# A change to a kernel

A Trainium2 kernel in raw Bass. Each change is traced through the code before it is run; then its result is given, and at the end why.

## The inputs

From the reference program:

~~~python
D_MODEL = 1024
BATCH = 1
SEQ = 256
DEPTH = 1
MIX_WIDTH = D_MODEL
FNET_WIDTH = MIX_WIDTH // 2
FNET_GROUPS = 4
FNET_GROUP_DIM = FNET_WIDTH // FNET_GROUPS
HEAD_DIM = 64
N_Q_HEADS = (MIX_WIDTH - FNET_WIDTH) // HEAD_DIM
N_KV_HEADS = 2
GQA_GROUP = N_Q_HEADS // N_KV_HEADS
ATTN_WIDTH = N_Q_HEADS * HEAD_DIM
KV_WIDTH = N_KV_HEADS * HEAD_DIM
IN_WIDTH = FNET_WIDTH + ATTN_WIDTH + 2 * KV_WIDTH
D_FF = 2752
GRID_W = 64
AXIS_DIM = HEAD_DIM // 2
ROPE_THETA = 10000.0
Q_BLOCK = 128
EPS = 1e-6
DEPTH_2 = 2
N_A = DEPTH_2 // 2
N_B = DEPTH_2 - N_A
CONV_W = 3
N_HEADS = 8
HEAD_DIM_2 = D_MODEL // N_HEADS
BLOCK = 256
TOPK = 3
Q_CHUNK = 32
ROT_DIM = HEAD_DIM_2 // 4
ROPE_THETA_2 = 500000.0
MEM_LEN = 256
MEM_HEADS = 4
MEM_HEAD_DIM = D_MODEL // MEM_HEADS
D_FF_2 = ((8 * D_MODEL + 3 * 256 - 1) // (3 * 256)) * 256
_drawn_inputs = setup_inputs
def setup_inputs(seed=0):
    out = dict(first_inputs(seed))
    for name, value in second_inputs(seed + 1).items():
        if name != "x":
            out[name + "_2"] = value
    return out
def setup_inputs(seed=0):
    import zlib
    import numpy as np
    out = dict(_drawn_inputs(seed))
    spreads = {}
    factors = {'fnet_b': 2.73,
     'q_norm': 8.0,
     'k_norm': 8.0,
     'norm_mem_2': 8.0,
     'norm_memkv_2': 8.0,
     'norm_ffn_2': 3.566,
     'norm_final_2': 2.799,
     'kv_norm_2': 8.0}
    for name, (base, spread) in spreads.items():
        noise = np.random.default_rng([zlib.crc32(name.encode()), seed]).standard_normal(out[name].shape)
        drawn = base * np.exp(spread * noise) if base else spread * noise
        out[name] = __import__('jax').numpy.asarray(drawn.astype(out[name].dtype))
    for name, factor in factors.items():
        out[name] = (out[name] * factor).astype(out[name].dtype)
    return out
~~~

## The kernel

This version passes the check below. Parts that the changes do not touch are left out, as marked.

~~~python
from contextlib import ExitStack
import numpy as np
import concourse.bass as bass
from concourse import mybir
F32 = mybir.dt.float32
F32R = mybir.dt.float32r
I32 = mybir.dt.int32
ALU = mybir.AluOpType
ACT = mybir.ActivationFunctionType
AX = mybir.AxisListType
P = 128
S = 256
D = 1024
KB = D // P
KP = KB // 2
NT = S // P
TILE = 16
RING = 3
FF = 22
LAST = 2752 % P
EPS = 1e-6
GQ_DIM, MEM_DIM, MOBA_DIM = 64, 256, 128
GQ_HEADS = 10
MEM0 = [("v", 0), ("q", 0), ("q", 1), ("q", 2), ("q", 3), ("v", 1), ("v", 2), ("v", 3)]
MOBA = [("k", 0), ("k", 1), ("v", 0), ("q", 0), ("q", 1), ("k", 2), ("q", 2), ("v", 1), ("k", 3), ("q", 3), ("v", 2), ("v", 3),
# ... lines 26 to 28 left out
PARTS = {"gqa": GQA, "mem0": MEM0, "moba": MOBA, "mem1": MEM1}
# ... lines 30 to 57 left out
PAIR, ROT, EMPTIED = {}, {}, {}
_r, _emptied = 0, {}
for _name, _pairs in PAIRS:
    if _name not in ADD:
        ROT[_name] = _r
    for _j, _p in enumerate(_pairs):
# ... lines 64 to 67 left out
        else:
            _r += 1
            _emptied[_p] = ("drained", _r)
AHEAD = {"gqa": 1, "mem0": 4, "moba": 5, "mem1": 3}
PIECES = {
    "gqa": {0: ([(1, 0, 3)], [(1, 3, 6)]), 1: ([], [(1, 6, 8), (2, 0, 1)]), 2: ([], [(2, 1, 4)]), 3: ([], [(2, 4, 7)]),
# ... lines 74 to 76 left out
    "moba": {0: ([(5, 0, 8)], [(6, 0, 8)]), 1: ([], [(7, 0, 8)]), 2: ([], [(8, 0, 8)]), 3: ([], [(9, 0, 8), (10, 0, 6)]),
             4: ([], [(10, 6, 8), (11, 0, 5)]), 5: ([], [(11, 5, 8), (12, 0, 5)]), 6: ([], [(12, 5, 8), (13, 0, 4)]),
             7: ([], [(13, 4, 8)])},
# ... lines 80 to 86 stand in the diff
           ("fnet_b", 4), ("q_norm", 1), ("k_norm", 1)]
CONSTS = [("head_ones", 2), ("ident", P), ("axial_cos", S), ("axial_sin", S), ("causal", P), ("inv_freq", 1)]
# ... lines 89 to 97 left out
FCOL, NF = columns(FOURIER)
SUMS = ["x0", "mem", "mix", "ffn2", "mix0", "mem0", "ffn0", "mix1", "mem1", "ffn1", "final"]
SUM = {n: i for i, n in enumerate(SUMS)}
FOLDED = [n for n in SUMS if n not in ("mix0", "final")]
FOLD = {n: i for i, n in enumerate(FOLDED)}
OPERANDS = ["x0", "memkv0", "mix", "ffn2", "mix0", "mem0", "ffn0", "memkv1", "kv", "mix1", "mem1", "ffn1"]
OPERAND = {n: i for i, n in enumerate(OPERANDS)}
GQ_UNITS = [(b, half) for b in range(4) for half in range(2)]
UNITS = {"gqa": 8, "mem0": 4, "moba": 8, "mem1": 4}
UNIT0 = {"gqa": 0, "mem0": 8, "moba": 12, "mem1": 20}
SCALE = {"gqa": GQ_DIM ** -0.5, "mem0": MEM_DIM ** -0.5, "moba": MOBA_DIM ** -0.5, "mem1": MEM_DIM ** -0.5}
# ... lines 109 to 114 left out
HALVES_SWAPPED = [(i + 16) % 32 for i in range(32)]
# ... lines 116 to 118 left out
def program(nc, weights, x_t, mem_t, vectors, consts, fourier, fnet_w, positions, out_t):
    ctx = ExitStack()
    with ctx:
        def sb(name, shape, dt=F32):
            return ctx.enter_context(nc.sbuf_tensor(name, shape, dt))
        def sem(name):
            return ctx.enter_context(nc.semaphore(name))
# ... lines 126 to 128 left out
        work = sb("work", [P, KB, S])
# ... lines 130 to 132 left out
        q_t = sb("q_t", [P, KB, S])
        k_t = sb("k_t", [P, KB, S])
# ... lines 135 to 140 left out
        m_cos = sb("m_cos", [32, S])
        m_sin = sb("m_sin", [32, S])
        pos = m_cos[:].bitcast(I32)
        r_x = sb("r_x", [P, S])
        r_m = sb("r_m", [P, S])
        r_1 = sb("r_1", [P, S])
        r_2 = sb("r_2", [P, S])
        diag = sb("diag", [P, NT, P])
        scratch = sb("scratch", [P, 8, S])
        rest_s = [sb(f"rest{i}", [P, 2, S]) for i in range(3)]
        small = sb("small", [P, 2, 4, NT])
        root = sb("root", [P, 3, 2 * GQ_HEADS])
# ... lines 153 to 158 stand in the diff
        probs_t = [scratch[:, 4 + 2 * i:6 + 2 * i, :] for i in range(2)]
        conv_s = [scratch[:, 0:2, :], scratch[:, 2:4, :]]
        tap_s = scratch[:, 4:6, :]
        mem = k_t[:]
        gv_t, gk_t, f_w = q_t[:, 4, :], q_t[:, 5, :], q_t[:, 6:8, :].rearrange("p a (b d) -> p (a b) d", d=P)
# ... lines 164 to 166 left out
        bank = ctx.enter_context(nc.psum_tensor("bank", [P, 8, 2 * S], F32))
        acc = [bank[:, 4 + i, :].rearrange("p (a s) -> p a s", a=2) for i in range(4)]
        stat = acc[3]
# ... lines 170 to 180 left out
        def both(t, n=2, rows=P):
            return t.rearrange("p (o s) -> p o s", o=1).to_broadcast([rows, n, S])
        def rows_of(tile, k0, k1):
            return tile.rearrange("p (m k) c -> p m k c", m=2)[:, :, k0:k1, :]
        def pair(b):
            return slice(2 * b, 2 * b + 2)
        landed = [sem(f"weights_landed{i}") for i in range(RING)]
        start_landed = [sem(f"start_landed{i}") for i in range(KP + 2 * (RING - 1))]
        start_hi, start_lo = sem("start_hi"), sem("start_lo")
        x_landed = [sem(f"x_landed{b}") for b in range(KP)]
        vec_landed, mem_landed, const_landed = sem("vec_landed"), sem("mem_landed"), sem("const_landed")
        fourier_landed = sem("fourier_landed")
        ones_set, pads_set = sem("ones_set"), sem("pads_set")
        weight_hi, weight_lo = sem("weight_hi"), sem("weight_lo")
        tile_done = sem("tile_done")
        rest_copied, drained = sem("rest_copied"), sem("drained")
        acc_done = sem("acc_done")
        gated, whole, h_rounded, h_split = sem("gated"), sem("whole"), sem("h_rounded"), sem("h_split")
        added = sem("added")
        rounded, split_done = sem("rounded"), sem("split_done")
        squared, folded, summed = sem("squared"), sem("folded"), sem("summed")
        factor, spread, spread_taken = sem("factor"), sem("spread"), sem("spread_taken")
        linked = sem("linked")
        trig_ready, trig_done = sem("trig_ready"), sem("trig_done")
        qk_squared, qk_sum, qk_root, qk_spread, qk_normed, qk_done = (
            sem(n) for n in ("qk_squared", "qk_sum", "qk_root", "qk_spread", "qk_normed", "qk_done"))
        v_turned, v_copied = sem("v_turned"), sem("v_copied")
        f_feat, f_feat_copied, f_seq, f_seq_copied, f_out, f_rounded, f_split = (
            sem(n) for n in ("f_feat", "f_feat_copied", "f_seq", "f_seq_copied", "f_out", "f_rounded", "f_split"))
        a_scores, a_max, a_exp, a_probs, a_turned, a_turned_copied, a_out, a_rounded, a_split = (
            sem(n) for n in ("a_scores", "a_max", "a_exp", "a_probs", "a_turned", "a_turned_copied", "a_out",
                             "a_rounded", "a_split"))
# ... lines 213 to 220 stand in the diff
        FOURIER_DMAS = 4 * 16
        def landings(t):
# ... lines 223 to 227 left out
        def plan(kind):
            units = []
            for n in range(UNITS[kind]):
                if kind == "gqa":
                    b, half = GQ_UNITS[n]
                    rows = slice(half * GQ_DIM, (half + 1) * GQ_DIM)
                    units.append(dict(q=[q_t[rows, b, :]], k=[gk_t[rows, :]], v=[v_s[:, :, 0:P]],
                                      rows=rows, blocks=(4 + b, 5 + b), causal=False))
                elif kind == "moba":
                    units.append(dict(q=[q_t[:, n, :]], k=[k_t[:, n, :]], v=[v_s[:, :, n * P:(n + 1) * P]],
                                      rows=slice(0, P), blocks=(n, n + 1), causal=True, v_tile=MOBA.index(("v", n // 2))))
                else:
                    parts = PARTS[kind]
                    units.append(dict(q=[q_t[:, 2 * n + i, :] for i in range(2)],
                                      k=[k_t[:, 2 * n + i, :] for i in range(2)],
                                      v=[v_s[:, :, (2 * n + i) * P:(2 * n + i + 1) * P] for i in range(2)],
                                      rows=slice(0, P), blocks=(2 * n, 2 * n + 2), causal=False,
# ... lines 245 to 252 stand in the diff
        @block.sync
        def _(sp):
            for b in range(KP):
                sp.dma_start(rows_of(raw[0][:], 2 * b, 2 * b + 2), rows_of(weights[0], 2 * b, 2 * b + 2)).then_inc(start_landed[b], 16)
                sp.dma_start(x[:, pair(b), :], x_t[:, pair(b), :]).then_inc(x_landed[b], 16)
# ... lines 258 to 276 left out
            sp.dma_start(mem, mem_t).then_inc(mem_landed, 16)
# ... lines 278 to 288 left out
            sp.wait_ge(a_scores, UNIT0["mem0"] + UNITS["mem0"])
            sp.dma_start(mem, mem_t).then_inc(mem_landed, 16)
            tiles(FIRST["gu2"] + 4, FIRST["down2"])
            down_tiles(2)
            tiles(FIRST["moba"], FIRST["down3"])
            down_tiles(3)
            for b in range(KP):
                sp.wait_ge(out_ready, b + 1)
                sp.dma_start(out_t[:, pair(b), :], work[:, pair(b), :]).then_inc(stored, 16)
            sp.wait_ge(stored, 16 * KP)
        @block.gpsimd
        def _(pool):
# ... lines 301 to 315 stand in the diff
                    for k in (2 * p, 2 * p + 1):
                        pool.tensor_scalar(x[:, k, :], x[:, k, :], v("final_norm", k), None, ALU.mult).then_inc(x_scaled, 1)
                    pool.wait_ge(x_scaled, 3 * p + 2)
                    pool.tensor_tensor(x[:, pair(p), :], x[:, pair(p), :], both(r_1[:]), ALU.mult).then_inc(x_scaled, 1)
                    pool.wait_ge(tap_whole, 2 * (p + 1))
                    pool.tensor_tensor(tap_s, tap_s, both(r_x[:]), ALU.mult).then_inc(tap_scaled, 1)
            for i, name in enumerate(FOLDED):
                for b in (1, 2):
                    pool.wait_ge(squared, KP * SUM[name] + b + 1)
                    if b > 1:
                        pool.wait_ge(folded, 2 * i + 1)
# ... lines 327 to 334 stand in the diff
                return pe.matmul(out, hi, a.rearrange("p a s -> p (a s)"), start=first, stop=False, skip_group_check=True)
            def with_rest(out, lo, a, last):
                return pe.matmul(out[:, S:2 * S], lo, a[:, 0, :], start=False, stop=last, skip_group_check=True)
            def square_tile(t, out, a, ready=None, beside={}, in_parts=False, ks=(0, KB), ms=2, cuts=()):
# ... lines 339 to 384 left out
            def sums(name, ks=None):
                pe.wait_ge(ones_set, 2)
                if SUM[name]:
                    pe.wait_ge(spread_taken, SUM[name])
                cols = 2 if name == "mix0" else 1
                at = acc[0] if name == "final" else stat
                blocks = [0, 1, 6, 7] if name in FOLD else list(range(KB))
                if name in FOLD:
                    pe.wait_ge(folded, 2 * (FOLD[name] + 1))
                for k in blocks[slice(*ks) if ks else slice(None)]:
                    if name not in FOLD and k % 2 == 0 or k == 6:
                        pe.wait_ge(squared, KP * SUM[name] + k // 2 + 1)
                    for n in range(NT):
                        mm = pe.matmul(at[:, 0, cols * n:cols * (n + 1)], work[:, k, n * P:(n + 1) * P],
                                       weigh[:, k, 0:cols], start=k == 0 and n == 0, stop=k == KB - 1, skip_group_check=True)
                if not ks or ks[1] == len(blocks):
                    mm.then_inc(summed, 1)
            def spread_diagonal(count, half, at=stat):
                pe.wait_ge(factor, count)
                for t in range(NT):
                    mm = pe.matmul(at[:, half, t * P:(t + 1) * P], ones[:], diag[:, t, :], start=True, stop=True)
                mm.then_inc(spread, 1)
            def spread_factor(name):
                spread_diagonal(SUM[name] + (2 if SUM[name] > SUM["mix0"] else 1), 1, acc[0] if name == "final" else stat)
            def norm(name, start=False):
                if start:
                    return {1: {7: lambda: sums(name)}, 2: {5: lambda: spread_factor(name)}}
                return {1: {1: lambda: sums(name), 7: lambda: spread_factor(name)}}
            def gate_up(n, name):
                phase = f"gu{n}"
                t0 = FIRST[phase]
                for j in range(FF):
# ... lines 417 to 421 left out
                    elif in_parts:
                        ready = lambda k: {0: [(start_lo, KP - 1 + j)], KB // 2: [(weight_lo, j + 1)]}.get(k, [])
                    square_tile(t0 + j, banks_for(phase, j), xn, ready=ready, in_parts=in_parts,
                                beside=norm(name, n == 0).get(j, {}), ms=1 if j == FF - 1 and n < 2 else 2,
                                cuts=((2, 4, 6) if j == 0 else (4,)) if in_parts else (6,) if j == 0 else ())
            def down(n_ffn, norm_name, beside={}):
# ... lines 428 to 443 left out
                def pass_begins(d):
                    if d:
                        pe.wait_ge(spread_taken, SUM[norm_name] + 1)
# ... lines 447 to 472 left out
            def part(kind, j, ks=(0, KB), **more):
                what = PARTS[kind][j][0]
# ... lines 475 to 480 left out
                    value_tile(t, out, src, ks=ks, beside=more.get("beside", {}))
                else:
                    square_tile(t, out, src, ks=ks, **more)
            def attention(kind):
                u0, units = UNIT0[kind], plan(kind)
                def pieces(n, i):
                    for j, k0, k1 in PIECES[kind].get(n, ([], []))[i]:
                        part(kind, j, ks=(k0, k1))
                def scores(*ns):
                    for n in ns:
                        u, a = u0 + n, units[n]
                        if u >= 2:
                            pe.wait_ge(a_exp, u - 1)
# ... lines 494 to 504 stand in the diff
                        keys = (t + 1) * P if units[ns[0]]["causal"] else S
                        for i in range(len(units[ns[0]]["q"])):
                            for n in ns:
                                a = units[n]
                                mm = pe.matmul(acc[(u0 + n) % 2][:, t, 0:keys], a["q"][i][:, t * P:(t + 1) * P],
                                               a["k"][i][:, 0:keys], start=i == 0, stop=i == len(a["q"]) - 1)
                    mm.then_inc(a_scores, len(ns))
                for j in range(AHEAD[kind]):
                    if PAIR[kind, j] == C:
                        pe.wait_ge(drained, ROT[kind] + j + 1)
                paired = kind == "gqa"
# ... lines 516 to 520 left out
                for n, a in enumerate(units):
# ... lines 522 to 536 left out
                    if "v_tile" in a:
                        pe.wait_ge(drained, ROT[kind] + a["v_tile"] + 1)
# ... lines 539 to 571 left out
            def feature_sums(g):
                pe.wait_ge(drained, ROT["w_in"] + 4 + g // 2)
# ... lines 574 to 578 left out
            for j in range(5):
                square_tile(FIRST["w_in"] + j, banks_for("w_in", j), xn, ready=operand("mix") if j == 0 else None,
                            beside={**norm("mix"), 3: {5: head_sums}, 4: {4: head_factors}}.get(j, {}))
# ... lines 582 to 587 left out
            for g in range(4):
# ... lines 589 to 598 left out
                part("gqa", 0, ks=((2, 3), (3, 4), (4, 6), (6, 8))[g])
# ... lines 600 to 604 left out
                pe.matmul(acc[3][:, 1, :], f_w[:, g, :], probs_t[g % 2][:, 0, :], start=True, stop=True).then_inc(f_out, 1)
            attention("gqa")
            residual("w_out", lambda k: [(f_split, 4)] if k == 0 else [(a_split, UNIT0["gqa"] + 2 * (k - 3))] if k >= 4 else [])
            gate_up(1, "ffn2")
            down(1, "ffn2")
            for j in range(COUNT["conv_in"]):
                square_tile(FIRST["conv_in"] + j, banks_for("conv_in", j), xn, ready=operand("mix0") if j == 0 else None,
                            beside={1: {5: lambda: spread_factor("mix0")}, 2: {5: lambda: spread_diagonal(SUM["mix0"] + 2, 0)}}.get(j, {}))
                if j == 0:
                    sums("mix0")
            residual("conv_out", lambda k: [(y_split, k // 2 + 1)])
            def memory_attention(layer):
                kind = f"mem{layer}"
                first = PARTS[kind].index(("q", 0))
                for j in range(AHEAD[kind]):
                    part(kind, j, **(dict(ready=operand(kind)) if j == first else {}), beside=norm(kind).get(j - first, {}))
                attention(kind)
                residual(f"mem_o{layer}", lambda k: [(a_split, UNIT0[kind] + k // 2 + 1)])
            memory_attention(0)
            gate_up(2, "ffn0")
            down(2, "ffn0")
            for j in range(AHEAD["moba"]):
                part("moba", j, **({0: dict(ready=operand("kv")), 3: dict(ready=operand("mix1"))}.get(j, {})),
                     beside=norm("mix1").get(j, {}))
# ... lines 629 to 636 left out
        def _(act):
# ... lines 638 to 648 left out
            def rest(name, j, col=None, factors=0):
                i, src = ROT[name] + j, pair_banks(name, j)[:, :, S:2 * S]
                act.wait_ge(tile_done, FIRST[name] + j + 1)
                if i >= 3:
                    act.wait_ge(drained, i - 2)
                if col is None:
                    act.activation(rest_s[i % 3][:], src, ACT.Copy).then_inc(rest_copied, 1)
                else:
                    act.wait_ge(factor, factors)
                    for n in range(NT):
                        e = act.activation(rest_s[i % 3][:, n, :], src[:, n, :], ACT.Copy, scale=col[:, n:n + 1])
                    e.then_inc(rest_copied, 1)
            def rest_part(kind, j):
                what = PARTS[kind][j][0]
                if what != "v":
                    rest(kind, j)
                elif kind == "moba":
                    rest(kind, j, col_x, SUM["mix1"] + 2)
                else:
                    rest(kind, j, col_m, SUM["mem"] + 1)
            def round_pair(b, src, gain, dst):
                for k in range(2 * b, 2 * b + 2):
                    e = act.activation(dst[:, k, 0, :], src[:, k, :], ACT.Copy, scale=v(gain, k))
                e.then_inc(rounded, 1)
            def square_pair(b, src):
                act.activation(work[:, pair(b), :], src[:, pair(b), :], ACT.Square).then_inc(squared, 1)
            def stream_pair(b, write, gain, name):
# ... lines 676 to 678 left out
                if b == 0:
                    act.wait_ge(summed, SUM[name])
# ... lines 681 to 686 left out
            def gate_up(n):
                phase = f"gu{n}"
                t0 = FIRST[phase]
                for j in range(FF):
# ... lines 691 to 700 left out
                    act.wait_ge(drained, ROT[phase] + j + 1)
# ... lines 702 to 704 left out
                    if n == 0 and j == 3:
                        act.wait_ge(mem_landed, 16)
                        act.wait_ge(summed, SUM["mem"])
                        for b in range(KP):
                            square_pair(b, mem)
            def down(n, gain, name, at_3=None):
# ... lines 711 to 718 left out
                after(t0 + FF // 2 - 2)
                stream_pair(2, write, gain, name)
# ... lines 721 to 727 stand in the diff
                    if u >= 2:
# ... lines 729 to 734 stand in the diff
                def pieces(n, i):
                    for j in ended(kind, n, i):
# ... lines 737 to 741 left out
                for n, a in enumerate(units):
                    u = u0 + n
# ... lines 744 to 748 left out
                    if a["causal"]:
                        act.activation(probs_t[u % 2][:, 0, :], acc[2][:, 0, :], ACT.Copy)
                        act.activation(probs_t[u % 2][:, 1, P:S], acc[2][:, 1, P:S], ACT.Copy).then_inc(a_turned_copied, 1)
                    else:
                        act.activation(probs_t[u % 2], acc[2], ACT.Copy).then_inc(a_turned_copied, 1)
# ... lines 754 to 760 left out
                    act.activation(h[a["rows"], b0:b1, 0, :], acc[3][a["rows"], 0:b1 - b0, :], ACT.Copy).then_inc(a_rounded, 1)
# ... lines 762 to 782 left out
            for j in range(3):
                rest("w_in", j)
                after(FIRST["w_in"] + j)
                act.wait_ge(drained, ROT["w_in"] + j + 1)
# ... lines 787 to 799 left out
            act.activation(v_s[:, :, 0:P], acc[3][:, 0, :].rearrange("p (t d) -> p t d", t=NT), ACT.Copy).then_inc(v_copied, 1)
            for g in range(4):
# ... lines 802 to 808 left out
                act.activation(h[:, g, 0, :], acc[3][:, 1, :], ACT.Identity, bias=v("fnet_b", g)).then_inc(f_rounded, 1)
# ... lines 810 to 816 left out
            def trig():
                act.wait_ge(trig_ready, 1)
                act.activation(m_sin[:], scratch[0:32, 6, :], ACT.Sin).then_inc(trig_done, 1)
                act.activation(m_cos[:], scratch[0:32, 7, :], ACT.Sin).then_inc(trig_done, 1)
            down(1, "gain2", "mix0", trig)
            for p in range(KP):
                for m in range(2):
# ... lines 824 to 829 left out
                    act.activation(tap_s[:, m, :], z_s[:, m, 2:S + 2], ACT.Copy, scale=v("conv_w", 2 * KB + k)).then_inc(tap_begun, 1)
# ... lines 831 to 833 left out
                act.activation(h[:, pair(p), 0, :], tap_s, ACT.Copy).then_inc(y_rounded, 1)
# ... lines 835 to 871 left out
        def _(dve):
            links = [0]
            def link(e):
                links[0] += 1
                e.then_inc(linked, 1)
                dve.wait_ge(linked, links[0])
# ... lines 878 to 891 left out
            def add_pair(write, b, scale):
# ... lines 893 to 900 left out
                dve.scalar_tensor_tensor(x[:, pair(b), :], out[:, :, 0:S], scale, x[:, pair(b), :], ALU.mult, ALU.add).then_inc(added, 1)
# ... lines 902 to 911 left out
            def inverse_root(n, done=None):
# ... lines 913 to 915 left out
                for step in range(ROOT_STEPS):
                    link(dve.tensor_tensor(t, y, y, ALU.mult))
                    link(dve.scalar_tensor_tensor(t, t, -0.5, m, ALU.mult, ALU.mult))
                    e = dve.scalar_tensor_tensor(y, t, 1.5, y, ALU.add, ALU.mult)
                    if done is not None and step == ROOT_STEPS - 1:
                        e.then_inc(done, 1)
                    else:
                        link(e)
            def on_diagonal(col):
                for t in range(NT):
                    e = dve.tensor_scalar(diag[:, t, :], c("ident"), col[:, t:t + 1], None, ALU.mult)
                e.then_inc(factor, 1)
            def factors(name, col, at=stat):
                dve.wait_ge(summed, SUM[name] + 1)
                link(dve.tensor_scalar(root[:, 0, 0:NT], at[:, 0, 0:NT], 1.0 / D, EPS, ALU.mult, ALU.add))
                inverse_root(NT)
                link(dve.tensor_copy(col[:], root[:, 1, 0:NT]))
                on_diagonal(col)
            def spread_to(name, r):
                dve.wait_ge(spread, SUM[name] + (2 if SUM[name] > SUM["mix0"] else 1))
                dve.tensor_copy(r[:], stat[:, 1, :]).then_inc(spread_taken, 1)
                dve.wait_ge(spread_taken, SUM[name] + 1)
            def whole_of(name, j, dst, told=None):
                i = ROT[name] + j
                dve.wait_ge(rest_copied, i + 1)
                e = dve.tensor_tensor(dst, pair_banks(name, j)[:, :, 0:S], rest_s[i % 3][:], ALU.add)
                if told is None:
                    link(e)
                else:
                    e.then_inc(told, 1)
            def scaled(name, j, dst, r):
                whole_of(name, j, dst)
                dve.tensor_tensor(dst, dst, both(r), ALU.mult).then_inc(drained, 1)
            def gate_up(n, name):
                phase = f"gu{n}"
                t0 = FIRST[phase]
                def scaled_halves(j):
# ... lines 953 to 959 left out
                    e.then_inc(drained, 1)
# ... lines 961 to 964 left out
                def rest(j, rows=P):
                    dve.wait_ge(h_rounded, FF * n + j + 1)
                    dve.tensor_tensor(h[0:rows, j, 1, :], gu_s[j % 3][0:rows, 0, :], h[0:rows, j, 0, :].bitcast(F32),
                                      ALU.subtract).then_inc(h_split, 1)
# ... lines 969 to 985 left out
            def down(n, gain, name, scale, between={}):
# ... lines 987 to 997 left out
                add_pair(write, 3, scale)
# ... lines 999 to 1002 left out
            def part(kind, j):
                what, i = PARTS[kind][j]
                of_memory = what == "m" if kind == "moba" else what != "q"
                if what == "v":
                    col, src, at = col_m if of_memory else col_x, pair_banks(kind, j), ROT[kind] + j
                    dve.wait_ge(rest_copied, at + 1)
                    for n in range(NT):
# ... lines 1010 to 1033 stand in the diff
                    dve.wait_ge(a_scores, u + 1)
                    if a["causal"]:
                        own = [acc[u % 2][:, t, t * P:(t + 1) * P] for t in range(NT)]
                        dve.tensor_tensor(own[0], own[0], c("causal"), ALU.add)
                        link(dve.tensor_tensor(own[1], own[1], c("causal"), ALU.add))
                        for t in range(NT):
                            e = dve.tensor_reduce(top[:, t:t + 1], acc[u % 2][:, t, 0:(t + 1) * P], AX.X, ALU.max)
# ... lines 1041 to 1047 stand in the diff
                    link(dve.reciprocal(small[:, u % 2, 3, :], small[:, u % 2, 2, :]))
                    for t in range(NT):
# ... lines 1050 to 1053 left out
                def rest(n):
                    u, a = u0 + n, units[n]
                    b0, b1 = a["blocks"]
                    dve.wait_ge(a_rounded, u + 1)
                    dve.tensor_tensor(h[a["rows"], b0:b1, 1, :], acc[3][a["rows"], 0:b1 - b0, :],
                                      h[a["rows"], b0:b1, 0, :].bitcast(F32), ALU.subtract).then_inc(a_split, 1)
                def pieces(n, i):
# ... lines 1061 to 1067 stand in the diff
                normalise(0)
                after(FIRST[kind] + AHEAD[kind] - 1)
                for n in range(len(units)):
                    if n:
                        rest(n - 1)
                    pieces(n, 0)
                    if n + 1 < len(units):
                        normalise(n + 1)
                    if n + 2 < len(units):
                        maxima(n + 2)
                    pieces(n, 1)
                rest(len(units) - 1)
# ... lines 1080 to 1114 left out
            def head_rope(g):
                part_t, n = head_group(g), 1 if g == 0 else 2
                partner = work[:, 4:4 + n, :]
# ... lines 1118 to 1123 left out
                dve.tensor_tensor(part_t, part_t, partner, ALU.add).then_inc(qk_done, 1)
            def group_rest(g):
                dve.wait_ge(f_rounded, g + 1)
                dve.scalar_tensor_tensor(h[:, g, 1, :], acc[3][:, 1, :], v("fnet_b", g), h[:, g, 0, :].bitcast(F32),
                                         ALU.add, ALU.subtract).then_inc(f_split, 1)
            def heads_in(j):
# ... lines 1130 to 1137 left out
                dve.tensor_tensor(gv_t, gv_t, r_x[:], ALU.mult).then_inc(drained, 1)
# ... lines 1139 to 1164 left out
            def trig():
                turn, red, quarter = scratch[0:32, 5, :], scratch[0:32, 6, :], scratch[0:32, 7, :]
# ... lines 1167 to 1171 left out
                for piece in TURN:
                    link(dve.scalar_tensor_tensor(red, turn, -piece, red, ALU.mult, ALU.add))
                link(dve.scalar_tensor_tensor(quarter, red, -1.0, red, ALU.mult, ALU.max))
                link(dve.tensor_scalar(red, red, -PI_BELOW, PI_BELOW, ALU.max, ALU.min))
                dve.tensor_scalar(quarter, quarter, -1.0, float(np.pi / 2), ALU.mult, ALU.add).then_inc(trig_ready, 1)
            down(1, "gain2", "mix0", 0.5, {1: trig})
            dve.wait_ge(summed, SUM["mix0"] + 1)
            sq = stat[:, 0, 0:2 * NT].rearrange("p (t w) -> p t w", w=2)
            link(dve.tensor_scalar(root[:, 0, 0:NT], sq[:, :, 0], 1.0 / D, EPS, ALU.mult, ALU.add))
            link(dve.tensor_scalar(root[:, 2, 0:NT], root[:, 0, 0:NT], EPS, None, ALU.mult))
            link(dve.scalar_tensor_tensor(root[:, 0, NT:2 * NT], sq[:, :, 1], 1.0 / D, root[:, 2, 0:NT], ALU.mult, ALU.add))
            inverse_root(2 * NT)
            dve.tensor_copy(col_1[:], root[:, 1, 0:NT])
            link(dve.tensor_copy(col_x[:], root[:, 1, NT:2 * NT]))
            on_diagonal(col_x)
            after(FIRST["conv_in"])
            dve.wait_ge(spread, SUM["mix0"] + 1)
            link(dve.tensor_copy(r_x[:], stat[:, 1, :]))
            on_diagonal(col_1)
            link(dve.tensor_tensor(r_2[:], r_x[:], r_x[:], ALU.mult))
            dve.wait_ge(pads_set, 1)
            for p in range(KP):
                for m in range(2):
# ... lines 1195 to 1197 left out
                    whole_of("conv_in", j, conv_s[0], drained)
                    dve.wait_ge(drained, ROT["conv_in"] + j + 1)
                    z, tap = z_s[:, m, :], tap_s[:, m, :]
                    link(dve.tensor_tensor(z[:, 2:S + 2], conv_s[0][:, 0, :], conv_s[0][:, 1, :], ALU.mult))
                    dve.tensor_tensor(z[:, 2:S + 2], z[:, 2:S + 2], r_2[:], ALU.mult).then_inc(z_whole, 1)
                    if j:
                        after(FIRST["conv_in"] + j)
                    dve.wait_ge(tap_begun, k + 1)
                    link(dve.scalar_tensor_tensor(tap, z[:, 1:S + 1], v("conv_w", KB + k), tap, ALU.mult, ALU.add))
                    dve.scalar_tensor_tensor(tap, z[:, 0:S], v("conv_w", k), tap, ALU.mult, ALU.add).then_inc(tap_whole, 1)
                if p == 0:
                    dve.wait_ge(spread, SUM["mix0"] + 2)
                    dve.tensor_copy(r_1[:], stat[:, 0, :]).then_inc(spread_taken, 1)
                j = 3 * p + 2
                whole_of("conv_in", j, conv_s[1], drained)
                after(FIRST["conv_in"] + j)
                dve.wait_ge(drained, ROT["conv_in"] + j + 1)
# ... lines 1215 to 1217 left out
                dve.tensor_tensor(h[:, pair(p), 1, :], tap_s, h[:, pair(p), 0, :].bitcast(F32), ALU.subtract).then_inc(y_split, 1)
            stream("conv_out", "norm_mem0", "mem0")
            after(FIRST["mem0"] - 1)
            def memory_attention(kind):
                ahead = PARTS[kind][0][0] != "q"
                if ahead:
                    part(kind, 0)
# ... lines 1225 to 1231 stand in the diff
                        after(FIRST[kind] + j)
                attention(kind)
            memory_attention("mem0")
            stream("mem_o0", "norm_ffn0", "ffn0")
            after(FIRST["gu2"] - 1)
            gate_up(2, "ffn0")
# ... lines 1238 to 1240 left out
            after(FIRST["moba"])
            factors("mix1", col_x)
            after(FIRST["moba"] + 1)
            def query_operand(b):
                rest_pair("mix1", b, x, "norm_mix1", h[:, KB:2 * KB])
# ... lines 1246 to 1263 stand in the diff
            memory_attention("mem1")
            stream("mem_o1", "norm_ffn1", "ffn1")
            after(FIRST["gu3"] - 1)
            gate_up(3, "ffn1")
            down(3, None, "final", 1.0)
            factors("final", col_x, acc[0])
            dve.wait_ge(spread, SUM["final"] + 2)
            dve.wait_ge(out_gained, 1)
            for b in range(KP):
                dve.tensor_tensor(work[:, pair(b), :], q_t[:, pair(b), :], both(acc[0][:, 1, :]), ALU.mult).then_inc(out_ready, 1)
def column_blocks(w):
    n = w.shape[1] // (2 * P)
# ... lines 1276 to 1279 left out
def gate_up_blocks(gate, up):
    whole = gate.shape[1] // P * P
    both = np.stack([a[:, :whole].reshape(D, -1, P) for a in (gate, up)], axis=2).reshape(D, 2 * whole)
    both = np.concatenate([both, gate[:, whole:], up[:, whole:]], axis=1)
    return column_blocks(np.pad(both, ((0, 0), (0, 2 * FF * P - both.shape[1]))))
# ... lines 1285 to 1288 left out
def constants():
# ... lines 1290 to 1297 left out
    sign = np.where(i % 32 < 16, -1.0, 1.0)[:, None]
# ... lines 1299 to 1341 left out
    for kind, parts in PARTS.items():
# ... lines 1343 to 1368 left out
~~~

## The check

Each version is built for the chip and then run in the instruction-level simulator with its race detector on. The run must end, and the outputs must be finite and agree with the reference within bounds. A version can fail by a data race, a semaphore race, a deadlock, NaN or inf, wrong values, a read of memory that it has not written, or a refusal by the build. The simulator fills memory that was never written with NaN and refuses most reads of bytes that still belong to an earlier tile.

## Change 1, to the kernel above

~~~diff
--- before.py
+++ after.py
@@ -80,7 +80,7 @@
     "mem1": {0: ([(3, 0, 8), (4, 0, 8), (5, 0, 2)], [(5, 2, 8), (6, 0, 8)]), 1: ([], [(7, 0, 8), (8, 0, 3)]),
              2: ([], [(8, 3, 8), (9, 0, 4)]), 3: ([(9, 4, 8)], [])},
 }
-ROPES = [("k", 0), ("k", 1), ("q", 1), ("k", 2), ("q", 2), ("k", 3), ("q", 3)]
+ROPES = [p for p in MOBA if p[0] in "qk"]
 VECTORS = [("ffn1_norm", KB), ("mix_norm", KB), ("ffn2_norm", KB), ("final_norm", KB), ("norm_mix0", KB),
            ("norm_mix1", KB), ("norm_mem0", KB), ("norm_mem1", KB), ("norm_memkv0", KB), ("norm_memkv1", KB),
            ("norm_ffn0", KB), ("norm_ffn1", KB), ("norm_final", KB), ("kv_norm", KB), ("conv_w", 3 * KB),
@@ -153,6 +153,7 @@
         col_x = sb("col_x", [P, NT])
         col_m = sb("col_m", [P, NT])
         col_1 = sb("col_1", [P, NT])
+        q_scale = sb("q_scale", [P, 2, NT])
         z_s = sb("z_s", [P, 2, S + 2])
         gu_s = [scratch[:, 2 * i:2 * i + 2, :] for i in range(3)]
         probs = [scratch[:, 2 * i:2 * i + 2, :] for i in range(2)]
@@ -213,8 +214,7 @@
         z_whole, tap_begun, tap_whole, tap_scaled = (sem(n) for n in ("z_whole", "tap_begun", "tap_whole", "tap_scaled"))
         y_whole, y_rounded, y_split = sem("y_whole"), sem("y_rounded"), sem("y_split")
         x_scaled = sem("x_scaled")
-        rope_swapped, rope_scaled, rope_done = sem("rope_swapped"), sem("rope_scaled"), sem("rope_done")
-        query_turned = sem("query_turned")
+        head_turned = sem("head_turned")
         out_gained, out_ready, stored = sem("out_gained"), sem("out_ready"), sem("stored")
         EMPTIES = {"added": added, "drained": drained}
         CONST_DMAS = 2 * 16
@@ -245,8 +245,6 @@
                                       qk_tile=max(parts.index(p) for p in (("q", n), ("k", n)) if p in parts),
                                       v_tile=parts.index(("v", n))))
             return units
-        def rope_partner(g):
-            return work[0:32, g % 2 * 2:g % 2 * 2 + 2, :]
         def ended(kind, n, i):
             return [piece[0] for piece in PIECES[kind].get(n, ([], []))[i] if piece[-1] == KB]
         block = ctx.enter_context(nc.Block())
@@ -301,15 +299,6 @@
             pool.memset(ones[:], 1.0).then_inc(ones_set, 1)
             pool.memset(weigh[:, :, 0:1], 1.0).then_inc(ones_set, 1)
             pool.memset(z_s[:, :, 0:2], 0.0).then_inc(pads_set, 1)
-            def block_rope():
-                pool.wait_ge(trig_done, 2)
-                for g, (what, j) in enumerate(ROPES):
-                    head, partner = (q_t if what == "q" else k_t)[0:32, pair(j), :], rope_partner(g)
-                    pool.wait_ge(rope_swapped, g + 1)
-                    pool.tensor_tensor(head, head, both(m_cos[:], 2, 32), ALU.mult).then_inc(rope_scaled, 1)
-                    pool.tensor_tensor(partner, partner, both(m_sin[:], 2, 32), ALU.mult).then_inc(rope_scaled, 1)
-                    pool.wait_ge(rope_scaled, 2 * g + 2)
-                    pool.tensor_tensor(head, head, partner, ALU.add).then_inc(rope_done, 1)
             def conv():
                 pool.wait_ge(spread_taken, SUM["mix0"] + 1)
                 for p in range(KP):
@@ -327,8 +316,6 @@
                     pool.tensor_tensor(work[:, 0:2, :], work[:, 0:2, :], work[:, pair(b), :], ALU.add).then_inc(folded, 1)
                 if name == "ffn2":
                     conv()
-                if name == "mix1":
-                    block_rope()
         @block.tensor
         def _(pe):
             def with_hi(out, hi, a, first):
@@ -494,11 +481,7 @@
                         if "qk_tile" in a:
                             pe.wait_ge(drained, ROT[kind] + a["qk_tile"] + 1)
                         if kind == "moba":
-                            if n < 2:
-                                pe.wait_ge(query_turned, 1)
-                                pe.wait_ge(rope_done, 1)
-                            else:
-                                pe.wait_ge(rope_done, ROPES.index(("q", n // 2)) + 1)
+                            pe.wait_ge(head_turned, ROPES.index(("q", n // 2)) + 1)
                         if kind == "gqa":
                             pe.wait_ge(qk_done, 2 if n < 4 else 3)
                     for t in range(NT):
@@ -721,7 +704,7 @@
                 stream_pair(3, write, gain, name)
                 after(t0 + FF // 2 - 1)
             def attention(kind):
-                u0, units, scale = UNIT0[kind], plan(kind), SCALE[kind]
+                u0, units = UNIT0[kind], plan(kind)
                 def exponentials(n):
                     u, a = u0 + n, units[n]
                     act.wait_ge(a_max, u + 1)
@@ -729,6 +712,7 @@
                         act.wait_ge(a_turned, u - 1)
                     for t in range(NT):
                         keys = (t + 1) * P if a["causal"] else S
+                        scale = SCALE[kind] if kind == "gqa" else q_scale[:, 0, t:t + 1]
                         e = act.activation(probs[u % 2][:, t, 0:keys], acc[u % 2][:, t, 0:keys], ACT.Exp, scale=scale,
                                            bias=small[:, u % 2, 1, t:t + 1], accum_out=small[:, u % 2, 2, t:t + 1])
                     e.then_inc(a_exp, 1)
@@ -1010,24 +994,25 @@
                         e = dve.scalar_tensor_tensor(v_s[:, n, 2 * P * i:2 * P * (i + 1)], src[:, n, 0:S], col[:, n:n + 1],
                                                      rest_s[at % 3][:, n, :], ALU.mult, ALU.add)
                     e.then_inc(drained, 1)
+                elif what == "q":
+                    whole_of(kind, j, q_t[:, pair(i), :], drained)
                 else:
-                    scaled(kind, j, (q_t if what == "q" else k_t)[:, pair(i), :], (r_m if of_memory else r_x)[:])
-            def swap_halves(what, j):
-                g, part_t = ROPES.index((what, j)), k_t if what == "k" else q_t
-                if g >= 2:
-                    dve.wait_ge(rope_done, g - 1)
+                    scaled(kind, j, k_t[:, pair(i), :], (r_m if of_memory else r_x)[:])
+            def query_factors(kind):
+                for i, sign in enumerate((1.0, -1.0)):
+                    e = dve.tensor_scalar(q_scale[:, i, :], col_x[:], sign * SCALE[kind], None, ALU.mult)
+                link(e)
+            def turn(what, j):
+                head, partner = (q_t if what == "q" else k_t)[0:32, pair(j), :], work[0:32, 4:6, :]
                 dve.wait_ge(drained, ROT["moba"] + MOBA.index((what, j)) + 1)
-                dve.stream_shuffle(rope_partner(g), part_t[0:32, pair(j), :], HALVES_SWAPPED).then_inc(rope_swapped, 1)
-            def turn_query():
-                head, partner = q_t[0:32, pair(0), :], work[0:32, 4:6, :]
-                dve.wait_ge(trig_done, 2)
-                dve.wait_ge(drained, ROT["moba"] + MOBA.index(("q", 0)) + 1)
+                if ROPES.index((what, j)):
+                    dve.wait_ge(head_turned, ROPES.index((what, j)))
                 link(dve.stream_shuffle(partner, head, HALVES_SWAPPED))
                 dve.tensor_tensor(head, head, both(m_cos[:], 2, 32), ALU.mult)
                 link(dve.tensor_tensor(partner, partner, both(m_sin[:], 2, 32), ALU.mult))
-                dve.tensor_tensor(head, head, partner, ALU.add).then_inc(query_turned, 1)
+                dve.tensor_tensor(head, head, partner, ALU.add).then_inc(head_turned, 1)
             def attention(kind):
-                u0, units, scale = UNIT0[kind], plan(kind), SCALE[kind]
+                u0, units = UNIT0[kind], plan(kind)
                 def maxima(n):
                     u, a = u0 + n, units[n]
                     top, low = small[:, u % 2, 0, :], small[:, u % 2, 1, :]
@@ -1041,7 +1026,10 @@
                         link(e)
                     else:
                         link(dve.tensor_reduce(top, acc[u % 2], AX.X, ALU.max))
-                    dve.tensor_scalar(low, top, -scale, None, ALU.mult).then_inc(a_max, 1)
+                    if kind == "gqa":
+                        dve.tensor_scalar(low, top, -SCALE[kind], None, ALU.mult).then_inc(a_max, 1)
+                    else:
+                        dve.tensor_tensor(low, top, q_scale[:, 1, :], ALU.mult).then_inc(a_max, 1)
                 def normalise(n):
                     u, a = u0 + n, units[n]
                     dve.wait_ge(a_exp, u + 1)
@@ -1061,7 +1049,7 @@
                     for j in ended(kind, n, i):
                         part(kind, j)
                         if kind == "moba" and MOBA[j] in ROPES:
-                            swap_halves(*MOBA[j])
+                            turn(*MOBA[j])
                         after(FIRST[kind] + j)
                 maxima(0)
                 maxima(1)
@@ -1225,7 +1213,7 @@
                 after(FIRST[kind])
                 factors(kind, col_x)
                 after(FIRST[kind] + 1)
-                spread_to(kind, r_x)
+                query_factors(kind)
                 for j in range(int(ahead), AHEAD[kind]):
                     part(kind, j)
                     if 1 < j < AHEAD[kind] - 1:
@@ -1246,18 +1234,20 @@
             query_operand(0)
             spread_to("mix1", r_x)
             part("moba", 0)
-            swap_halves("k", 0)
+            query_factors("moba")
             for b in range(1, KP):
                 query_operand(b)
+            dve.wait_ge(trig_done, 2)
             part("moba", 1)
-            swap_halves("k", 1)
+            turn("k", 0)
             after(FIRST["moba"] + 2)
             part("moba", 2)
+            turn("k", 1)
             part("moba", 3)
-            turn_query()
+            turn("q", 0)
             after(FIRST["moba"] + 3)
             part("moba", 4)
-            swap_halves("q", 1)
+            turn("q", 1)
             attention("moba")
             stream("moba_o", "norm_mem1", "mem1")
             after(FIRST["mem1"] - 1)
~~~

### Trace

1. The diff, in order.
 - `ROPES` becomes the q/k entries of `MOBA`, adding ("q",0).
 - New SBUF buffer `q_scale` [P, 2, NT], fp32.
 - Semaphores `rope_swapped`, `rope_scaled`, `rope_done`, `query_turned` go; `head_turned` arrives.
 - `rope_partner` (work[0:32, 0:4]) goes.
 - Pool loses `block_rope` and its call after the fold of mix1.
 - PE scores for moba wait on `head_turned`.
 - ACT exponentials take `q_scale[:, 0, t:t+1]` outside gqa.
 - DVE `part` for q becomes `whole_of(..., drained)`, without `r_x`; k keeps `scaled`.
 - DVE gains `query_factors` and `turn` in work[0:32, 4:6].
 - DVE maxima multiply by `q_scale[:, 1, :]` outside gqa.
 - DVE `memory_attention` swaps `spread_to(kind, r_x)` for `query_factors(kind)`.
 - The moba prologue is reordered around `turn`.

2. `ROPES`. MOBA's printed order gives k0, k1, q0, q1, k2, q2, k3, q3, eight entries at indices 0 to 7. DVE calls `turn` for k0, k1, q0, q1 in the prologue, then for k2, q2, k3, q3 from `pieces`, each after its `part`. The increments follow the indices. Scores for units 0 and 1 wait for 3, units 2 and 3 for 4, units 4 and 5 for 6, units 6 and 7 for 8. Does the k of the same pair come first? k0 is 1, k1 is 2, k2 is 5 (before q2 at 6), k3 is 7 (before q3 at 8). All covered.

3. `q_scale` size: 2*2*4 = 16 bytes of data per partition, small growth. Is it written before it is read? `factors(kind, col_x)` links its write of `col_x`. `query_factors` writes slices i=0 and i=1, and `link(e)` waits on the second. The Trainium skill says a same-engine read after write through a [P,1] operand needs a wait. The second instruction's link covers i=1, read on DVE by maxima. ACT reads i=0 only after `a_max`, which is incremented by a later DVE operation behind that wait; the DVE starts each operation after the previous pipe drains and its queue is FIFO. The cross-engine path closes.

4. Operand legality. `scale=` as a [P,1] SBUF pointer is allowed by the ScalarE page, and `bias` is already one. `dve.tensor_tensor(low, top, q_scale[:, 1, :], ALU.mult)` has three [P, 2] operands in SBUF on quadrant 0. `top` is linked. The factor is `-SCALE * col_x`, and `col_x` is positive (an inverse root), so the max of unscaled scores stays the max after scaling. Query row position t*P+p matches `col_x[:, t]`. The arithmetic is sound.

5. `part` for q. `whole_of(kind, j, dst, drained)` waits `rest_copied` at i+1, adds and increments `drained` once. `scaled` also incremented it once. Bank release counts are unchanged.

6. `turn`, first trip k0: wait `drained` for part 0, shuffle linked, head times cos unlinked, partner times sin linked, then the add. Head times cos is one operation before the linked one, so an intervening DVE operation and the wait on the later one separate it from the add. `if ROPES.index(...)` is false for k0. For q1 (index 3) it waits `head_turned` 3, protecting partner reuse. The prologue waits `trig_done` 2, which was raised back in `down(1)`. Does work[0:32, 4:6] clash with the fold or the sums of mix1? `factors("mix1")` waits `summed`, which follows `folded`, so those reads are complete. Closed.

7. `spread_to` removal. The removed function body holds more than the copy:
 `dve.tensor_copy(r[:], stat[:, 1, :]).then_inc(spread_taken, 1)` and `dve.wait_ge(spread_taken, SUM[name] + 1)`.
 Does anything still raise `spread_taken` for mem0? `query_factors` increments only `linked`, through `link(e)`. `factors` increments `linked` and `factor`. `memory_attention` shows no other increment in its hunk.

8. Numbers. SUM: x0 0, mem 1, mix 2, ffn2 3, mix0 4, mem0 5, ffn0 6, mix1 7, mem1 8, ffn1 9, final 10. Before the change each norm but final contributes one increment. That for mix0 is `dve.tensor_copy(r_1[:], stat[:, 0, :]).then_inc(spread_taken, 1)`, taking the count to 5; Pool's `conv` wait for `SUM["mix0"] + 1` = 5 precedes it in numbering and is satisfied by it. PE `sums("mem0")` waits `spread_taken` >= 5: passes. PE `spread_factor("mem0")` waits `factor` 5+2 = 7, which DVE's `on_diagonal` gives (mix0 gives two). Its `spread` increment no longer has a DVE reader there, but later counts are unaffected.

9. After mem0 the count stays at 5 instead of 6. PE then enters `gate_up(2, "ffn0")`, where `norm("ffn0")` places `sums` in tile 1: `if SUM[name]: pe.wait_ge(spread_taken, SUM[name])` is a wait for 6. Who could raise it? The next DVE increment would be the spread for ffn0, and that needs `spread` from PE after `factor`, which needs `summed` >= 7 from this same `sums("ffn0")`. PE waits for DVE and DVE waits for PE.

10. Could a left-out line supply the sixth increment? The unseen lines are unchanged. In the old code `spread_to("mem0")` followed its own increment with a wait for 6 to order its copy, and each later norm but final waits for its own index plus one. An additional increment elsewhere would have let those waits pass early. The printed counts fit exactly one per norm but final, so no spare exists.

11. Does something fail before ffn0 in mem0? The first v part is `part(kind, 0)`, scaled by `col_m`. Parts 1 to 3 are q0, q1, q2 drained by `whole_of`. The second spread matmul writes half 1 of `stat`; later writes of that bank are by PE in program order. Attention in mem0 then runs with `drained`, `a_scores`, `a_max`, `a_exp` all unchanged in count. `residual("mem_o0")` and its stream wait on `a_split` and `added`. Nothing printed stops earlier.

12. Forecast: the rope and scale rewrites hold together, but the dropped `spread_taken` increment at mem0 leaves PE waiting for 6 with 5 reached, on every schedule. The run should stop in the norm of ffn0 as a hang; mem1 would repeat the shortfall.

Verdict before the run: it deadlocks (chance of passing: 3 in 100).

### Result

The version deadlocked.

~~~text
DeadlockException: Deadlock detected!
simulate(): machine quiescent with 18 timeline(s) still parked — deadlock:
  core 0 I-11718: parked on SemWait { wait: SyncWait { sync_type: semaphore, id: 138, ant_name: Some("summed"), wait_mode: sem_ge_imm, wait_value: Some(7), wait_reg: None }, receive_overhead_ns: 7 }
  core 0 I-316: parked on SemWait { wait: SyncWait { sync_type: semaphore, id: 124, ant_name: Some("weight_lo"), wait_mode: sem_ge_imm, wait_value: Some(111), wait_reg: None }, receive_overhead_ns: 0 }
  core 0 I-4774: parked on SemWait { wait: SyncWait { sync_type: semaphore, id: 141, ant_name: Some("spread_taken"), wait_mode: sem_ge_imm, wait_value: Some(6), wait_reg: None }, receive_overhead_ns: 12 }
[cut]
~~~

## Trying a fix

Steps 7 to 9 hold: PE in `sums("ffn0")` waits for `spread_taken` 6, and DVE in `factors("ffn0")` for `summed` 7. The `weight_lo` 111 waiter likely queues behind them; the rest is cut. `query_factors` must raise the missing count for mem0 and mem1, but not for moba.

~~~diff
--- before.py
+++ after.py
@@ -1002,5 +1002,9 @@
                 for i, sign in enumerate((1.0, -1.0)):
                     e = dve.tensor_scalar(q_scale[:, i, :], col_x[:], sign * SCALE[kind], None, ALU.mult)
-                link(e)
+                if kind in SUM:
+                    e.then_inc(spread_taken, 1)
+                    dve.wait_ge(spread_taken, SUM[kind] + 1)
+                else:
+                    link(e)
             def turn(what, j):
                 head, partner = (q_t if what == "q" else k_t)[0:32, pair(j), :], work[0:32, 4:6, :]
@@ -1214,4 +1218,5 @@
                 factors(kind, col_x)
                 after(FIRST[kind] + 1)
+                dve.wait_ge(spread, SUM[kind] + 2)
                 query_factors(kind)
                 for j in range(int(ahead), AHEAD[kind]):
~~~

The counts again reach 6 at mem0 and 9 at mem1; moba is no key of `SUM`, so `spread_to("mix1")` alone gives 8. The wait for `spread` stands where `spread_to` had it, so `diag` and the bank keep their old order. The wait on `spread_taken` also covers the write of `q_scale`. The remaining risk is a fault in the new rope or scale path that the hang hid, which steps 2 to 6 make unlikely. Chance of passing: 87 in 100.

The patched version passed the check.

The run confirms the missing increment. The patched version, not run on a chip, cures the fault by restoring the count for mem0 and mem1, and the `r_x` copy stays dropped. On the printed lines `dve.wait_ge(spread, SUM[kind] + 2)` adds more order than needed: nothing reads that spread, and the next `on_diagonal` already follows `summed`. It gives up the query factors' independence of the spread. No run tested that line alone.

## Why change 1 failed

The rule comes from the code: a wait for at least a count passes only once the increments made, from whichever instructions, add up to that count. Before the change, the `spread_to(kind, r_x)` call in `memory_attention` supplied one increment for each memory norm, along with the copy. A chip would hang too (not run), since the Trainium skill's page "Debugging Trainium Hangs" names unsatisfiable semaphore waits as a cause.

The trace in hindsight. The forecast was right, by the real cause. Step 7 decided it by opening the removed call; steps 8 and 9 gave the numbers. Step 10 reasoned about left-out lines; the parked PE wait confirms that no spare increment existed. Step 11's doubt about an earlier stop in mem0 is settled, since the run reached the ffn0 norm. One sentence of step 3 is too broad: the DVE does not start every operation only after the previous pipe has drained, as the Trainium skill's page "VectorE: DVE Perf Modes" has an operation that is not held start earlier. The `q_scale` path rests instead on the wait after its second write, which stands before every later DVE operation, `a_max` included. Step 12's repeat at mem1 was not run; the patched version does not have it, because the mended `query_factors` also serves mem1. The passing run fits the closures of the rope and scale rewrites on the simulator only.

To carry over. When a call to a helper is removed because its data is no longer needed, list every increment inside the helper and recount each later wait on those semaphores, above all waits computed from a position in a list.
